# A change to a kernel

A Trainium2 kernel in Tile. Each change is traced through the code before it is run; then its result is given, and at the end why.

## The inputs

From the reference program:

~~~python
D_MODEL = 1024
BATCH = 1
SEQ = 1024
DEPTH = 2
GRID_W = 64
CTX_LEN = 256
W_CONV = D_MODEL
W_LRU = D_MODEL
W_EVEN = W_CONV + W_LRU
N_LRU_HEADS = 8
LRU_HEAD_DIM = W_LRU // N_LRU_HEADS
CONV_WIDTH = 31
CONV_PAD = (15, 15)
SHORT_CONV_WIDTH = 4
SHORT_CONV_PAD = (2, 1)
LRU_C = 8.0
W_POOL = 2 * D_MODEL
POOL_WINDOWS = (2, 4, 8, 16)
N_POOL_GROUPS = len(POOL_WINDOWS)
POOL_GROUP_DIM = W_POOL // N_POOL_GROUPS
N_EVEN = (DEPTH + 1) // 2
N_ODD = DEPTH // 2
RMS_EPS = 1e-6
LN_EPS = 1e-5
kernel_name = "hybrid_conv_rglru_pool_prefix_dit"
_drawn_inputs = setup_inputs
def setup_inputs(seed: int = 0) -> dict:
    key = jax.random.key(seed)
    ks = jax.random.split(key, 32)
    f32 = jnp.float32
    def nrm(k, shape, s):
        return s * jax.random.normal(k, shape, f32)
    ua = jax.random.uniform(ks[20], (N_EVEN, 2, W_LRU), f32, 0.9, 0.999)
    pa = ua ** (1.0 / LRU_C)
    lam = jnp.log(pa) - jnp.log1p(-pa)
    return {
        "x": nrm(ks[0], (BATCH, SEQ, D_MODEL), 1.0),
        "c": nrm(ks[1], (BATCH, D_MODEL), 1.0),
        "ctx": nrm(ks[2], (BATCH, CTX_LEN, D_MODEL), 1.0),
        "c_ctx": nrm(ks[3], (D_MODEL,), 1.0),
        "norm_g": 1.0 + nrm(ks[4], (DEPTH, D_MODEL), 0.1),
        "mod_w": nrm(ks[5], (DEPTH, D_MODEL, 3 * D_MODEL), 0.5 * D_MODEL ** -0.5),
        "mod_b": nrm(ks[6], (DEPTH, 3 * D_MODEL), 0.02),
        "ev_w_in": nrm(ks[7], (N_EVEN, D_MODEL, 3 * W_CONV + 2 * W_LRU), D_MODEL ** -0.5),
        "ev_conv_w": nrm(ks[8], (N_EVEN, CONV_WIDTH, W_CONV), CONV_WIDTH ** -0.5),
        "ev_conv_b": nrm(ks[9], (N_EVEN, W_CONV), 0.02),
        "ev_ln_g": 1.0 + nrm(ks[10], (N_EVEN, W_CONV), 0.1),
        "ev_ln_b": nrm(ks[11], (N_EVEN, W_CONV), 0.02),
        "ev_sconv_w": nrm(ks[12], (N_EVEN, SHORT_CONV_WIDTH, W_LRU), SHORT_CONV_WIDTH ** -0.5),
        "ev_sconv_b": nrm(ks[13], (N_EVEN, W_LRU), 0.02),
        "ev_w_r": nrm(ks[14], (N_EVEN, 2, N_LRU_HEADS, LRU_HEAD_DIM, LRU_HEAD_DIM), LRU_HEAD_DIM ** -0.5),
        "ev_b_r": nrm(ks[15], (N_EVEN, 2, W_LRU), 0.02),
        "ev_w_i": nrm(ks[16], (N_EVEN, 2, N_LRU_HEADS, LRU_HEAD_DIM, LRU_HEAD_DIM), LRU_HEAD_DIM ** -0.5),
        "ev_b_i": nrm(ks[17], (N_EVEN, 2, W_LRU), 0.02),
        "ev_lam": lam,
        "ev_w_out": nrm(ks[18], (N_EVEN, W_EVEN, D_MODEL), W_EVEN ** -0.5),
        "od_w_in": nrm(ks[21], (N_ODD, D_MODEL, 2 * W_POOL), D_MODEL ** -0.5),
        "od_w_grp": nrm(ks[22], (N_ODD, N_POOL_GROUPS, POOL_GROUP_DIM, POOL_GROUP_DIM), POOL_GROUP_DIM ** -0.5),
        "od_scale": 1.0 + nrm(ks[23], (N_ODD, W_POOL), 0.1),
        "od_w_out": nrm(ks[24], (N_ODD, W_POOL, D_MODEL), W_POOL ** -0.5),
        "final_g": 1.0 + nrm(ks[25], (D_MODEL,), 0.1),
    }
def setup_inputs(seed=0):
    import zlib
    import numpy as np
    out = dict(_drawn_inputs(seed))
    spreads = {}
    factors = {'ctx': 9.584,
     'ev_conv_b': 8.0,
     'ev_ln_g': 6.256,
     'ev_ln_b': 32.485,
     'ev_b_r': 51.438,
     'ev_b_i': 25.016,
     'od_scale': 3.492}
    for name, (base, spread) in spreads.items():
        noise = np.random.default_rng([zlib.crc32(name.encode()), seed]).standard_normal(out[name].shape)
        drawn = base * np.exp(spread * noise) if base else spread * noise
        out[name] = __import__('jax').numpy.asarray(drawn.astype(out[name].dtype))
    for name, factor in factors.items():
        out[name] = (out[name] * factor).astype(out[name].dtype)
    return out
~~~

## The kernel

This version passes the check below. Parts that the changes do not touch are left out, as marked.

~~~python
from contextlib import ExitStack
import numpy as np
import concourse.bass as bass
import concourse.tile as tile
from concourse import mybir
from concourse._compat import with_exitstack
F32 = mybir.dt.float32
F32R = mybir.dt.float32r
AF = mybir.ActivationFunctionType
ALU = mybir.AluOpType
PSUM = bass.MemoryType.PSUM
P = 128
S = 1024
C = 256
E = C + S
D = 1024
KT = D // P
H = 512
HALF = (slice(0, H), slice(H, S))
ROW = 64
WINDOWS = (2, 4, 8, 16)
PADW = 8
PW = ROW + 2 * PADW
NR = H // ROW
O_CONVW = 0
O_CONVB = O_CONVW + KT * 31
O_LNG = O_CONVB + KT
O_L4 = O_LNG + KT
O_SCW = O_L4 + KT
O_SCB = O_SCW + KT * 4
O_BR = O_SCB + KT
O_BI = O_BR + 2 * KT
O_LAM = O_BI + 2 * KT
O_NG = O_LAM + 2 * KT
O_MB = O_NG + 2 * KT
O_OS = O_MB + 2 * 3 * KT
O_FG = O_OS + 2 * KT
N_SM = O_FG + KT
BOPS = ("b11", "t2", "b21", "t1", "t3", "t4", "b22")
@with_exitstack
def body(ctx, tc, xT, ctxT, cc, modT, win, gw, wout, wu, grp, wg, wo1, small, edge, ident, outT):
    nc = tc.nc
    mult, add, sub = ALU.mult, ALU.add, ALU.subtract
    base = ctx.enter_context(tc.tile_pool(name="base", bufs=1))
    dpool = ctx.enter_context(tc.tile_pool(name="dpool", bufs=16))
    xpool = ctx.enter_context(tc.tile_pool(name="xpool", bufs=KT))
    wpool = ctx.enter_context(tc.tile_pool(name="wpool", bufs=2))
    tpool = ctx.enter_context(tc.tile_pool(name="tpool", bufs=4))
    apool = ctx.enter_context(tc.tile_pool(name="apool", bufs=2))
    pm = ctx.enter_context(tc.tile_pool(name="pm", bufs=4, space=PSUM))
    pc = ctx.enter_context(tc.tile_pool(name="pc", bufs=2, space=PSUM))
    dram = ctx.enter_context(tc.tile_pool(name="dram", bufs=1, space=bass.MemoryType.DRAM))
    wfold = [dram.tile([4, P, KT, P], F32, tag=f"wfold{g}", name=f"wfold{g}") for g in range(4)]
    yb_raw = [dram.tile([P, S], F32, tag=f"yb_raw{j}", name=f"yb_raw{j}") for j in range(KT)]
    y_raw = [{n: dram.tile([P, 2 * S], F32, tag=f"y_{n}_{p}", name=f"y_{n}_{p}") for n in BOPS} for p in range(2)]
    x1_part = [dram.tile([P, S], F32, tag=f"x1_part{j}", name=f"x1_part{j}") for j in range(KT)]
    def dtile(name, dt=F32):
        return dpool.tile([P, S], dt, tag="d", name=name)
    def xtile(name, dt=F32):
        return xpool.tile([P, S], dt, tag="x", name=name)
    def ttile(name):
        return tpool.tile([P, H], F32, tag="t", name=name)
    def atile(name):
        return apool.tile([P, NR * PW], F32, tag="acc", name=name)
    def psum(name):
        return pm.tile([P, H], F32, tag="mm", name=name)
    def split(src, hi, lo, eng):
        return (nc.scalar.copy(hi, src),
                eng.tensor_tensor(out=lo, in0=src, in1=hi.bitcast(F32), op=sub))
    def wload(src, name, eng, n=D, out=None):
        raw = wpool.tile([P, n], F32, tag="wr", name=f"wr_{name}")
        nc.sync.dma_start(raw, src)
        if out is None:
            hi = wpool.tile([P, n], F32R, tag="wh", name=f"wh_{name}")
            lo = wpool.tile([P, n], F32R, tag="wl", name=f"wl_{name}")
        else:
            hi, lo = out(f"wh_{name}", F32R), out(f"wl_{name}", F32R)
        split(raw, hi, lo, eng)
        return hi, lo
    def mm3(ps, w, xs, cols, ks=KT):
        hi, lo = w
        xh, xl = xs
        for k in range(ks):
            kc = slice(k * P, (k + 1) * P)
            nc.tensor.matmul(ps, hi[:, kc], xh[k][:, cols], start=(k == 0), stop=False)
            nc.tensor.matmul(ps, hi[:, kc], xl[k][:, cols], start=False, stop=False)
            nc.tensor.matmul(ps, lo[:, kc], xh[k][:, cols], start=False, stop=(k == ks - 1))
    sm = base.tile([P, N_SM], F32, name="sm")
    nc.sync.dma_start(sm, small)
    eg = base.tile([P, 4 * 16], F32, name="eg")
    nc.sync.dma_start(eg, edge)
    def col(o, n=1):
        return sm[:, o : o + n]
    ones = base.tile([P, P], F32, name="ones")
    nc.vector.memset(ones, 1.0 / D)
    eps_r = base.tile([P, 1], F32, name="eps_r")
    nc.vector.memset(eps_r, 1e-6)
    eps_l = base.tile([P, 1], F32, name="eps_l")
    nc.vector.memset(eps_l, 1e-5)
    tiny = base.tile([P, 1], F32, name="tiny")
    nc.vector.memset(tiny, 1e-34)
    NL = 2 * KT
    lam = col(O_LAM, NL)
    chalf = base.tile([P, NL], F32, name="chalf")
    cneg = base.tile([P, NL], F32, name="cneg")
    sa = base.tile([P, NL], F32, name="sa")
    sb = base.tile([P, NL], F32, name="sb")
    sz = base.tile([P, NL], F32, name="sz")
    nc.scalar.activation(sa, lam, AF.Abs)
    nc.scalar.activation(sa, sa, AF.Exp, scale=-1.0)
    nc.vector.tensor_scalar(out=sb, in0=sa, scalar1=2.0, scalar2=None, op0=add)
    nc.vector.reciprocal(sb, sb)
    nc.vector.tensor_tensor(out=sz, in0=sa, in1=sb, op=mult)
    nc.vector.tensor_tensor(out=sb, in0=sz, in1=sz, op=mult)
    nc.vector.memset(sa, 1.0 / 17.0)
    for n in range(7, -1, -1):
        nc.vector.tensor_tensor(out=sa, in0=sa, in1=sb, op=mult)
        nc.vector.tensor_scalar(out=sa, in0=sa, scalar1=1.0 / (2 * n + 1), scalar2=None, op0=add)
    nc.vector.tensor_tensor(out=sa, in0=sa, in1=sz, op=mult)
    nc.vector.tensor_scalar(out=sb, in0=lam, scalar1=-1.0, scalar2=0.0, op0=mult, op1=ALU.max)
    nc.vector.scalar_tensor_tensor(out=sa, in0=sa, scalar=2.0, in1=sb, op0=mult, op1=add)
    nc.vector.tensor_scalar(out=chalf, in0=sa, scalar1=4.0, scalar2=None, op0=mult)
    nc.vector.tensor_scalar(out=cneg, in0=sa, scalar1=-8.0, scalar2=None, op0=mult)
    def rstd(acc, eps, name):
        n = acc.shape[-1]
        ps = pc.tile([P, S], F32, tag="cv", name=f"ms_{name}")
        nc.tensor.matmul(ps[:, :n], ones, acc, start=True, stop=True)
        rt = ttile(f"sq_{name}")
        nc.scalar.activation(rt[:, :n], ps[:, :n], AF.Sqrt, bias=eps)
        nc.vector.reciprocal(acc, rt[:, :n])
    m0 = base.tile([P, 2, 3 * KT], F32, name="m0")
    a0 = base.tile([P, 2, KT], F32, name="a0")
    m1 = base.tile([P, 1, 3 * KT], F32, name="m1")
    a1 = base.tile([P, 1, KT], F32, name="a1")
    def mod_tile(t, l, m, raw, vecs, junk):
        for i, vec in enumerate(vecs):
            nc.vector.scalar_tensor_tensor(out=junk, in0=raw, scalar=1.0, in1=vec,
                                           op0=mult, op1=mult, accum_out=t[:, i, m : m + 1])
        n = len(vecs)
        v = t[:, :n, m]
        nc.vector.tensor_tensor(out=v, in0=v, in1=col(O_MB + l * 3 * KT + m).to_broadcast([P, n]), op=add)
    def mod_scale(t, a, l, k):
        n = t.shape[1]
        nc.vector.scalar_tensor_tensor(out=a[:, :, k], in0=t[:, :, KT + k], scalar=1.0,
                                       in1=col(O_NG + l * KT + k).to_broadcast([P, n]), op0=add, op1=mult)
    def load_c(i, t, part=slice(0, D)):
        nc.sync.dma_start(t, cc[i, part].partition_broadcast(P))
        nc.scalar.activation(t, t, AF.Silu)
    def fold(g, raw_tile, out_tile, g_tile=None, w_tile=None):
        g_tile = g_tile or dtile
        gh, gl = [], []
        for i in range(2):
            raw = raw_tile(f"graw_{g}_{i}")
            nc.sync.dma_start(raw, grp[g, i])
            th = g_tile(f"gh_{g}_{i}", F32R)
            tl = g_tile(f"gl_{g}_{i}", F32R)
            split(raw, th, tl, nc.vector)
            gh += [th[:, 0:H], th[:, H:D]]
            gl += [tl[:, 0:H], tl[:, H:D]]
        yield
        if w_tile is not None:
            ws = [wload(wu[g, kp], f"wu_{g}_{kp}", nc.gpsimd, out=w_tile[kp]) for kp in range(KT // 2)]
            yield
        for kp in range(KT // 2):
            wh, wl = wload(wu[g, kp], f"wu_{g}_{kp}", nc.gpsimd) if w_tile is None else ws[kp]
            o = None
            for s in range(2):
                ps = psum(f"fold_{g}_{kp}_{s}")
                for i in range(4):
                    kc = slice(i * 2 * P + s * P, i * 2 * P + (s + 1) * P)
                    nc.tensor.matmul(ps, wh[:, kc], gh[i], start=(i == 0), stop=False)
                    nc.tensor.matmul(ps, wh[:, kc], gl[i], start=False, stop=False)
                    nc.tensor.matmul(ps, wl[:, kc], gh[i], start=False, stop=(i == 3))
                dst = wfold[g][:, :, 2 * kp : 2 * kp + 2, :]
                if out_tile is None:
                    o = vtile(f"fo_{g}_{kp}_{s}")
                    nc.scalar.copy(o, ps)
                    nc.scalar.dma_start(dst[:, :, s, :].rearrange("m p c -> p m c"),
                                      o.rearrange("p (m c) -> p m c", c=P))
                    continue
                if s == 0:
                    o = out_tile(f"fo_{g}_{kp}")
                nc.scalar.copy(o.rearrange("p (m s c) -> p s m c", s=2, c=P)[:, s],
                               ps.rearrange("p (m c) -> p m c", c=P))
            if out_tile is not None:
                nc.sync.dma_start(dst.rearrange("m p s c -> p m (s c)"),
                                  o.rearrange("p (m c) -> p m c", c=2 * P))
            yield
    cpool = tc.alloc_tile_pool(name="cpool", bufs=1)
    cL = cpool.tile([P, D], F32, name="cL")
    hh, hl, ch, cl = [], [], [], []
    with ExitStack() as sctx:
        fpool = sctx.enter_context(tc.tile_pool(name="fpool", bufs=3))
        mpool = sctx.enter_context(tc.tile_pool(name="mpool", bufs=4))
        spool = sctx.enter_context(tc.tile_pool(name="spool", bufs=1))
        def rawm(name):
            return mpool.tile([P, D], F32, tag="m", name=name)
        def fo_tile(name):
            return fpool.tile([P, D], F32, tag="fo", name=name)
        folds = (u for g in range(2) for u in fold(g, rawm, fo_tile))
        def fold_some(n):
            for _ in range(n):
                next(folds, None)
        cC = spool.tile([P, D], F32, name="cC")
        cx = [spool.tile([P, D], F32, name=f"cx_{i}") for i in range(2)]
        xs = []
        acc = [atile("ssq0"), atile("ssq1")]
        accc = spool.tile([P, C], F32, name="ssqc")
        def sumsq(acc_, v, n, first, name):
            if first:
                nc.scalar.activation(acc_[:, :n], v, AF.Square)
            else:
                q = ttile(name)
                nc.scalar.activation(q[:, :n], v, AF.Square)
                nc.gpsimd.tensor_tensor(out=acc_[:, :n], in0=acc_[:, :n], in1=q[:, :n], op=add)
        junk = spool.tile([P, D], F32, name="junk")
        def modulation(k):
            for m in (k, KT + k):
                raw = rawm(f"mod0_{m}")
                nc.sync.dma_start(raw, modT[0, m])
                mod_tile(m0, 0, m, raw, (cL, cC), junk)
            mod_scale(m0, a0, 0, k)
        cth = [cpool.tile([P, D], F32R, name=f"cth{i}") for i in range(2)]
        ctl = [cpool.tile([P, D], F32R, name=f"ctl{i}") for i in range(2)]
        def modulate(k):
            t = xs[k]
            for h in range(2):
                nc.vector.tensor_tensor(out=t[:, HALF[h]], in0=t[:, HALF[h]], in1=acc[h][:, :H], op=mult)
            nc.scalar.activation(t, t, AF.Identity, bias=m0[:, 0, k : k + 1], scale=a0[:, 0, k : k + 1])
            th, tl = dtile(f"h0h_{k}", F32R), dtile(f"h0l_{k}", F32R)
            split(t, th, tl, nc.vector)
            hh.append(th)
            hl.append(tl)
            i, q4 = k // 4, k % 4
            cs = slice(q4 * C, (q4 + 1) * C)
            nc.gpsimd.tensor_scalar(out=cx[i][:, cs], in0=cx[i][:, cs], scalar1=a0[:, 1, k : k + 1],
                                    scalar2=m0[:, 1, k : k + 1], op0=mult, op1=add)
            ch.append(cth[i][:, cs])
            cl.append(ctl[i][:, cs])
            if q4 == 3:
                split(cx[i], cth[i], ctl[i], nc.gpsimd)
        fold_some(2)
        load_c(0, cL)
        load_c(1, cC)
        for k in range(KT):
            t = xtile(f"x_{k}")
            nc.sync.dma_start(t, xT[k])
            xs.append(t)
            for h in range(2):
                sumsq(acc[h], t[:, HALF[h]], H, k == 0, f"xsq_{k}_{h}")
            if k % 2:
                modulation(k // 2)
                fold_some(1)
        for h in range(2):
            rstd(acc[h][:, :H], eps_r, f"x{h}")
        for i in range(2):
            nc.sync.dma_start(cx[i].rearrange("p (k n) -> p k n", n=C),
                              ctxT[4 * i : 4 * i + 4].rearrange("k p n -> p k n"))
            for q4 in range(4):
                sumsq(accc, cx[i][:, q4 * C : (q4 + 1) * C], C, i + q4 == 0, f"csq_{i}_{q4}")
        rstd(accc, eps_r, "c")
        for i in range(2):
            v = cx[i].rearrange("p (k n) -> p k n", n=C)
            nc.vector.tensor_tensor(out=v, in0=v, in1=accc.unsqueeze(1).to_broadcast([P, 4, C]), op=mult)
        for k in range(KT):
            if k < KT // 2:
                modulation(KT // 2 + k)
            modulate(k)
            fold_some(1)
    with ExitStack() as actx:
        upool = actx.enter_context(tc.tile_pool(name="upool", bufs=4, reuse_waits="tile"))
        lpool = actx.enter_context(tc.tile_pool(name="lpool", bufs=6, reuse_waits="tile"))
        def utile(name, dt=F32):
            return upool.tile([P, E], dt, tag="u", name=name)
        def ltile(name, dt=F32):
            return lpool.tile([P, E], dt, tag="l", name=name)
        def recurrence(j, uc, gates):
            rs, ius, ats = gates[0::2], gates[1::2], []
            for d in range(2):
                cd = d * KT + j
                at = ltile(f"a{j}_{d}")
                ats.append(at)
                nc.scalar.activation(at, rs[d], AF.Exp, scale=cneg[:, cd : cd + 1])
                th = nc.scalar.activation(rs[d], rs[d], AF.Tanh, scale=chalf[:, cd : cd + 1])
                nc.gpsimd.tensor_tensor(out=ius[d], in0=ius[d], in1=uc, op=mult)
            for d in range(2):
                r, iu, at = rs[d], ius[d], ats[d]
                with tc.issue_after(th.ins):
                    nc.scalar.activation(r, r, AF.Sqrt, bias=tiny)
                nc.gpsimd.tensor_tensor(out=iu, in0=iu, in1=r, op=mult)
                nc.vector.scalar_tensor_tensor(out=iu, in0=at, scalar=1.0, in1=iu, op0=add, op1=mult)
# ... lines 292 to 302 left out
            nc.gpsimd.tensor_tensor(out=hs[:, C:], in0=hs[:, C:], in1=ius[1][:, C:], op=add)
            nc.sync.dma_start(yb_raw[j], hs[:, C:])
            m = 2 * KT + j
            raw = ltile(f"mod0_{m}")
            nc.sync.dma_start(raw[:, :D], modT[0, m])
            mod_tile(m0, 0, m, raw[:, :D], (cL,), raw[:, :D])
        state = None
        us = []
        def project_xb(j):
            w = wload(win[3 * KT + j], f"xb{j}", nc.gpsimd)
            xb = utile(f"xb{j}")
            for h in range(2):
                ps = psum(f"xb{j}_{h}")
                mm3(ps, w, (hh, hl), HALF[h])
                nc.scalar.copy(xb[:, C + h * H : C + (h + 1) * H], ps)
            ps = psum(f"xbc{j}")
            mm3(ps[:, :C], w, (ch, cl), slice(0, C))
            nc.scalar.copy(xb[:, :C], ps[:, :C])
            return xb
        xb = project_xb(0)
        for j in range(KT):
            uc = utile(f"uc{j}")
            nc.scalar.activation(uc, xb, AF.Identity, bias=col(O_SCB + j), scale=col(O_SCW + 4 * j + 2))
            for a, b in ((0, C), (C, E)):
                for k, o in ((0, -2), (1, -1), (3, 1)):
                    lo_, hi_ = a + max(0, -o), b - max(0, o)
                    nc.vector.scalar_tensor_tensor(out=uc[:, lo_:hi_], in0=xb[:, lo_ + o : hi_ + o],
                                                   scalar=col(O_SCW + 4 * j + k), in1=uc[:, lo_:hi_],
                                                   op0=mult, op1=add)
            uh, ul = utile(f"uh{j}", F32R), utile(f"ul{j}", F32R)
            split(uc, uh, ul, nc.gpsimd)
            w = wload(win[KT + j], f"vg{j}", nc.gpsimd)
            sg = []
            for h in range(2):
                ps = psum(f"vg{j}_{h}")
                mm3(ps, w, (hh, hl), HALF[h])
                t = ttile(f"sg{j}_{h}")
                nc.scalar.activation(t, ps, AF.Sigmoid)
                sg.append(t)
            w = wload(win[j], f"va{j}", nc.gpsimd)
            u = xtile(f"u{j}")
            us.append(u)
            for h in range(2):
                ps = psum(f"va{j}_{h}")
                mm3(ps, w, (hh, hl), HALF[h])
                nc.vector.tensor_tensor(out=u[:, HALF[h]], in0=ps, in1=sg[h], op=mult)
            if j > 0:
                recurrence(j - 1, *state)
            if j + 1 < KT:
                xb = project_xb(j + 1)
            gwh, gwl = wload(gw[j], f"gw{j}", nc.gpsimd, n=4 * P)
            gates = []
            for d in range(2):
# ... lines 356 to 368 left out
    d2pool = ctx.enter_context(tc.tile_pool(name="d2pool", bufs=16, reuse_waits="tile"))
    vpool = ctx.enter_context(tc.tile_pool(name="vpool", bufs=2, reuse_waits="tile"))
    def d2tile(name, dt=F32):
        return d2pool.tile([P, S], dt, tag="d2", name=name)
    hpool = ctx.enter_context(tc.tile_pool(name="hpool", bufs=1))
    m1p = hpool.tile([P, 2 * KT, 2], F32, name="m1p")
    cH = hpool.tile([P, H], F32, name="cH")
    def vtile(name):
        return vpool.tile([P, H], F32, tag="v", name=name)
    KH = KT // 2
    def operand(ops, name, alloc, x):
        hi = [alloc(f"{x}_{name}h{i}", F32R) for i in range(2)]
        lo = [alloc(f"{x}_{name}l{i}", F32R) for i in range(2)]
        halves = lambda ts: [t[:, h] for t in ts for h in HALF]
        ops[name] = halves(hi), halves(lo)
    def split_op(ops, name, i, src):
        hi, lo = ops[name]
        return split(src, hi[i], lo[i], nc.gpsimd if i % 2 else nc.vector)
    def block_sums(b11, b12, b21, b22, t3, eng):
        eng.tensor_tensor(out=t3, in0=b22, in1=b12, op=sub)
        eng.tensor_tensor(out=b12, in0=b12, in1=b11, op=sub)
        eng.tensor_tensor(out=b11, in0=b22, in1=b12, op=sub)
        eng.tensor_tensor(out=b21, in0=b11, in1=b21, op=sub)
        return dict(t2=b11, t1=b12, t3=t3, t4=b21, b22=b22)
    loaded = [None]
    def wquad(src, name, ring):
        raw = []
        for i in range(2):
            r = wpool.tile([P, D], F32, tag="wr", name=f"wr_{name}_{i}")
# ... lines 398 to 401 left out
        def op(v, i, eng):
            t = ring(f"wq_{name}_{i}")
            split(v, t[:, HALF[0]], t[:, HALF[1]], eng)
            return t
# ... lines 406 to 418 left out
    def prod(ps, w, op, first, last):
        xh, xl = op
        for k in range(KH):
            hi, lo = w[:, k * P : (k + 1) * P], w[:, H + k * P : H + (k + 1) * P]
            nc.tensor.matmul(ps, hi, xh[k], start=(first and k == 0), stop=False,
                             skip_group_check=not first)
            nc.tensor.matmul(ps, hi, xl[k], start=False, stop=False, skip_group_check=not first)
            mm = nc.tensor.matmul(ps, lo, xh[k], start=False, stop=(k == KH - 1),
                                  skip_group_check=not first)
        return mm
    EVAC = 1000
    def quad(w, name, ops, put, ahead=None):
        p1, p2, p3, p4, p5, p6, p7 = w
        a = psum(f"qa_{name}")
        prod(a, p1, ops["b11"], True, False)
        s1 = ttile(f"s1_{name}")
        with tc.high_priority(offset=EVAC):
            evac_a = nc.scalar.copy(s1, a)
        b = psum(f"qb_{name}")
        prod(b, p6, ops["t2"], True, False)
        s2 = ttile(f"s2_{name}")
        with tc.high_priority(offset=EVAC):
            evac_v = nc.vector.tensor_tensor(out=s2, in0=b, in1=s1, op=add)
        prod(a, p2, ops["b21"], False, True)
        with tc.high_priority(offset=EVAC):
            put(0, 0, a, None, None)
        c = psum(f"qc_{name}")
        prod(c, p5, ops["t1"], True, False)
        s3 = ttile(f"s3_{name}")
        with tc.high_priority(offset=EVAC):
            nc.scalar.copy(s3, c)
        w = None
        if ahead is not None:
            with tc.issue_after(evac_a.ins), tc.issue_after(evac_v.ins):
                w = ahead()
        prod(b, p7, ops["t3"], False, True)
        with tc.high_priority(offset=EVAC):
            nc.vector.tensor_tensor(out=s1, in0=b, in1=s1, op=add)
        with tc.high_priority(offset=EVAC):
            put(1, 1, s3, s1, add)
        d = psum(f"qd_{name}")
        prod(d, p4, ops["t4"], True, True)
        with tc.high_priority(offset=EVAC):
            put(1, 0, s1, d, sub)
        prod(c, p3, ops["b22"], False, True)
        with tc.high_priority(offset=EVAC):
            put(0, 1, s2, c, add)
        return w
    def wr_tile(name):
        return wpool.tile([P, D], F32, tag="wr", name=name)
# ... lines 469 to 471 left out
        th, tl = d2tile(f"ybh{j}", F32R), d2tile(f"ybl{j}", F32R)
# ... lines 473 to 484 left out
    for j0 in range(0, KT, 2):
        acps = []
        for j in (j0, j0 + 1):
            acp = pc.tile([P, S], F32, tag="cv", name=f"conv{j}")
# ... lines 489 to 509 left out
    for h in range(2):
        ps = pc.tile([P, S], F32, tag="cv", name=f"mu{h}")[:, :H]
# ... lines 512 to 535 left out
    def mod_halves():
        for q in range(2):
            load_c(0, cH, HALF[q])
            for k in range(KT):
                for n in (k, KT + k):
# ... lines 541 to 544 left out
                    if q:
                        nc.vector.scalar_tensor_tensor(out=m1[:, 0, n : n + 1], in0=m1p[:, n, 0:1],
                                                       scalar=m1p[:, n, 1:2], in1=col(O_MB + 3 * KT + n),
                                                       op0=add, op1=add)
                if q:
                    mod_scale(m1, a1, 1, k)
                yield
    mods = mod_halves()
    for j in range(KT):
        u = us[j]
        for h in range(2):
            nc.vector.tensor_tensor(out=u[:, HALF[h]], in0=u[:, HALF[h]], in1=lnacc[h][:, :H], op=mult)
        nc.scalar.activation(u, u, AF.Silu, bias=col(O_L4 + j), scale=col(O_LNG + j))
    ya = {}
    for name in BOPS[:4]:
        operand(ya, name, d2tile, "ya")
    kept = {name: [] for name in BOPS[4:]}
    for i in range(KH):
        for j in (i, KH + i):
            w = wload(win[2 * KT + j], f"ga{j}", nc.gpsimd)
            for h in range(2):
                ps = psum(f"ga{j}_{h}")
                mm3(ps, w, (hh, hl), HALF[h])
                nc.scalar.activation(ps, ps, AF.Silu)
                v = us[j][:, HALF[h]]
                nc.vector.tensor_tensor(out=v, in0=v, in1=ps, op=mult)
# ... lines 571 to 573 left out
        split_op(ya, "b21", i, b21)
        t1, t2, t3, t4 = b11, ttile(f"yat2_{i}"), b12, b21
        nc.vector.tensor_tensor(out=t1, in0=b12, in1=b11, op=sub)
        nc.vector.tensor_tensor(out=t3, in0=b22, in1=b12, op=sub)
        nc.vector.tensor_tensor(out=t2, in0=b22, in1=t1, op=sub)
        nc.vector.tensor_tensor(out=t4, in0=t2, in1=b21, op=sub)
        split_op(ya, "t2", i, t2)
        split_op(ya, "t1", i, t1)
        for name, v in zip(BOPS[4:], (t3, t4, b22)):
            kept[name].append(v)
        for _ in range((6, 6, 4, 0)[i]):
            next(mods)
    ring_n = 0
    def ring_w(name):
        nonlocal ring_n
        tag = ("wh", "wl", "d", "d")[ring_n % 4]
        ring_n += 1
        return dtile(name, F32R) if tag == "d" else wpool.tile([P, D], F32R, tag=tag, name=name)
    def wo_weights(m):
        return wquad([wout[m + i, 0] for i in range(2)], f"woa{m}", ring_w)
    def added(gate, m, i, h, x, y, op, dst=None):
        t = vtile(f"xp{m}_{i}_{h}")
        dst = t if dst is None else dst
        nc.sync.dma_start(t, x1_part[m + i][:, HALF[h]])
        if y is not None:
            eng = nc.gpsimd if (i, h) == (1, 1) else nc.vector
            eng.tensor_tensor(out=x, in0=x, in1=y, op=op)
        nc.vector.scalar_tensor_tensor(out=dst, in0=x, scalar=gate[:, 0, 2 * KT + m + i : 2 * KT + m + i + 1],
                                       in1=t, op0=mult, op1=add)
        nc.sync.dma_start(x1_part[m + i][:, HALF[h]], dst)
    w0 = wo_weights(0)
    for name in BOPS[4:]:
# ... lines 606 to 608 left out
    x1 = [None] * KT
    nacc = [atile("n1acc0"), atile("n1acc1")]
    def square_acc(acc_, v, first, name):
        if first:
            nc.scalar.activation(acc_, v, AF.Square)
        else:
            q = ttile(name)[:, : v.shape[-1]]
            nc.scalar.activation(q, v, AF.Square)
            nc.vector.tensor_tensor(out=acc_, in0=acc_, in1=q, op=add)
    def woa(m, w, ahead):
        def put(i, h, x, y, op):
            if (i, h) == (0, 0):
                for q in range(2):
                    x1[m + q] = xtile(f"x1_{m + q}")
            v = x1[m + i][:, HALF[h]]
            added(m0, m, i, h, x, y, op, v)
            square_acc(nacc[h][:, :H], v, (m, i) == (0, h), f"n1q{m}_{i}_{h}")
        return quad(w, f"woa{m}", ya, put, ahead)
    idD = cH[:, :P]
    nc.sync.dma_start(idD, ident)
    def rstd_cols(acc, name):
        n = acc.shape[-1]
        nt = n // P
        ps = pc.tile([P, S], F32, tag="cv", name=f"ms_{name}")
        r = hpool.tile([P, H // P], F32, tag="rc", name=f"rc_{name}")[:, :nt]
        for c in range(nt):
            nc.tensor.matmul(ps[:, c : c + 1], acc[:, c * P : (c + 1) * P], ones[:, 0:1], start=True, stop=True)
        nc.scalar.activation(r, ps[:, :nt], AF.Sqrt, bias=eps_r)
        nc.vector.reciprocal(r, r)
        t = ttile(f"dg_{name}")[:, :n]
        nc.vector.tensor_tensor(out=t.rearrange("p (c t) -> p c t", t=P),
                                in0=idD.unsqueeze(1).to_broadcast([P, nt, P]),
                                in1=r.unsqueeze(2).to_broadcast([P, nt, P]), op=mult)
        nc.tensor.matmul(ps[:, H : H + n], ones, t, start=True, stop=True)
        return ps[:, H : H + n]
    fold2 = fold(2, wr_tile, None, d2tile, [None, None, dtile, dtile])
    fold3 = fold(3, wr_tile, None, d2tile, [dtile] * 4)
    for m in range(0, KT, 2):
        w0 = woa(m, w0, (lambda: wo_weights(m + 2)) if m < KT - 2 else None)
    dsh = hpool.tile([P, KH], F32, name="dsh")
    nc.vector.tensor_tensor(out=dsh, in0=m1[:, 0, KH:KT], in1=m1[:, 0, 0:KH], op=sub)
    rs = [rstd_cols(nacc[h][:, :H], f"n1{h}") for h in range(2)]
    for f in (fold2, fold2, fold3, fold3):
        next(f)
    for f in (fold2, fold3):
        for _ in f:
            pass
    def ring_x(name):
        return xpool.tile([P, S], F32R, tag="x", name=name)
    first_ring = iter(["wh", "wl", "wh", "wl"])
    def ring_first(name):
        tag = next(first_ring, None)
        return dtile(name, F32R) if tag is None else wpool.tile([P, D], F32R, tag=tag, name=name)
    def v_weights(m, ring):
        return wquad([wfold[(m + i) // 4][(m + i) % 4].rearrange("p k c -> p (k c)") for i in range(2)], f"v{m}", ring)
    bx = {}
    def split_x(name, i, src, shift, eng):
        hi, lo = bx[name]
        if shift is None:
            split(src, hi[i], lo[i], eng)
        else:
            nc.scalar.activation(hi[i], src, AF.Identity, bias=shift)
            nc.vector.scalar_tensor_tensor(out=lo[i], in0=src, scalar=shift, in1=hi[i].bitcast(F32), op0=add, op1=sub)
    def scaled(h, k):
        v = x1[k][:, HALF[h]]
        nc.vector.scalar_tensor_tensor(out=v, in0=v, scalar=a1[:, 0, k : k + 1], in1=rs[h], op0=mult, op1=mult)
        return v
    def shift(k):
        return m1[:, 0, k : k + 1]
    for name in ("b11", "b21"):
# ... lines 679 to 682 left out
    for i in range(KH):
        split_x("b11", i, scaled(0, i), shift(i), None)
    wv0 = v_weights(0, ring_first)
    for i in range(KH):
        b11, b21 = x1[i][:, HALF[0]], scaled(0, KH + i)
        split_x("b21", i, b21, shift(KH + i), None)
        b12, b22 = scaled(1, i), scaled(1, KH + i)
        t = block_sums(b11, b12, b21, b22, ttile(f"xt3_{i}"), nc.vector)
        split_x("t2", i, t["t2"], shift(KH + i), None)
        split_x("t1", i, t["t1"], None, nc.gpsimd)
        split_x("t3", i, t["t3"], dsh[:, i : i + 1], None)
        split_x("t4", i, t["t4"], None, nc.gpsimd)
        split_x("b22", i, b22, shift(KH + i), None)
    fin = [None, None]
    def rows(t):
        return t.rearrange("p (r t) -> p r t", t=ROW)
    def pool(m, h, vp):
# ... lines 700 to 720 left out
        nc.vector.tensor_tensor(out=left, in0=left,
                                in1=eg[:, eo : eo + hw].unsqueeze(1).to_broadcast([P, NR, hw]), op=mult)
        if hw > 1:
            right = cur[:, :, PADW + ROW - hw + 1 : PADW + ROW]
            nc.vector.tensor_tensor(out=right, in0=right,
                                    in1=eg[:, eo + 8 : eo + 8 + hw - 1].unsqueeze(1).to_broadcast([P, NR, hw - 1]),
                                    op=mult)
        inner = cur[:, :, PADW : PADW + ROW]
        token = vp[:, :, PADW : PADW + ROW]
        nc.vector.scalar_tensor_tensor(out=token, in0=inner, scalar=1.0 / win_, in1=token, op0=mult, op1=sub)
    NK = 2 * KT
    ys = [None] * NK
    def y_store(m, name, v):
        part, i = divmod(m // 2, KH)
        nc.sync.dma_start(y_raw[part][name][:, i * H : (i + 1) * H], v)
    def y_blocks(m):
        return [ys[m + q][:, h] for q in range(2) for h in HALF]
    def y_keep(m):
        b11, b12, b21, b22 = y_blocks(m)
        for name, v in (("b11", b11), ("b21", b21), ("b22", b22)):
            y_store(m, name, v)
    def y_sums(m):
        t = block_sums(*y_blocks(m), vtile(f"yt3_{m}"), nc.vector)
        for name in BOPS[1:2] + BOPS[3:6]:
            y_store(m, name, t[name])
    def y_operand(ops, part, name, raw_tile, alloc):
        hi, lo = [], []
        for q in range(2):
            r = raw_tile(f"yr_{part}_{name}_{q}")
            nc.sync.dma_start(r, y_raw[part][name][:, q * S : (q + 1) * S])
            hi.append(alloc(f"y{part}_{name}h{q}", F32R))
            lo.append(alloc(f"y{part}_{name}l{q}", F32R))
            split(r, hi[q], lo[q], nc.vector if q or name == "b22" else nc.gpsimd)
        halves = lambda ts: [t[:, h] for t in ts for h in HALF]
        ops[name] = halves(hi), halves(lo)
    yops = [{}, {}]
    def y_operands(part, raws, names=BOPS, alloc=None):
        for name in names:
            y_operand(yops[part], part, name, next(raws),
                      alloc or (dtile if name in ("b11", "b21", "t4") else d2tile))
    def wo_ring(tags):
        def ring(name):
            tag = next(tags)
            if tag == "d":
                return dtile(name, F32R)
            if tag == "x":
                return xpool.tile([P, S], F32R, tag="x", name=name)
            return wpool.tile([P, D], F32R, tag=tag, name=name)
        return ring
    def wo1_weights(part, m):
        return wquad([wo1[m + i, part] for i in range(2)], f"wo{part}_{m}", wo1_ring)
    wo1_ring = wo_ring(iter(["x", "x", "x", "wh", "wl", "wh", "wl"] + ["wh", "wl", "d", "d"] * 14))
    vps = []
    for m in range(0, NK, 2):
        wv = wv0 if m == 0 else v_weights(m, ring_x)
        if m == 0:
            for i in range(4):
                vp = wpool.tile([P, D], F32, tag=("wh", "wl")[i % 2], name=f"vp{i}")[:, : NR * PW]
# ... lines 779 to 782 left out
        def to_tokens(i, h, x, y, op):
            if y is None:
                nc.scalar.copy(token[i][h], rows(x))
            else:
                eng = nc.gpsimd if (i, h) == (1, 1) else nc.vector
                eng.tensor_tensor(out=token[i][h], in0=rows(x), in1=rows(y), op=op)
        def to_gate(i, h, x, y, op):
            v = ys[m + i][:, HALF[h]]
            if y is None:
                nc.scalar.activation(v, x, AF.Silu)
            else:
                eng = nc.gpsimd if (i, h) == (1, 1) else nc.vector
                eng.tensor_tensor(out=v, in0=x, in1=y, op=op)
                nc.scalar.activation(v, v, AF.Silu)
# ... lines 797 to 817 left out
        def first_weights():
            w = wo1_weights(0, 0)
            y_operands(0, iter([xtile] * 7), BOPS[4:])
            return w
# ... lines 822 to 828 left out
    GAINED = (1, 2, 3)
    def square_fin(m, h, cols, v):
        first = fin[h] is None
        if first:
            fin[h] = atile(f"fin{h}")
        square_acc(fin[h][:, cols], v, first, f"fq{m}_{h}_{cols.start}")
        if m in GAINED:
            nc.scalar.activation(v, v, AF.Identity, scale=col(O_FG + m))
    for m in range(0, KT, 2):
        def put(i, h, x, y, op):
            added(m1, m, i, h, x, y, op)
            if (m, i, h) == (0, 0, 1):
                y_sums(NK - 2)
        def nxt():
            if m < KT - 2:
                return wo1_weights(0, m + 2)
            w = wo1_weights(1, 0)
            y_operands(1, iter([xtile] * 2), BOPS[5:])
            return w
# ... lines 848 to 854 left out
    def gated(k, v, x):
        return nc.vector.scalar_tensor_tensor(out=v, in0=x, scalar=m1[:, 0, 2 * KT + k : 2 * KT + k + 1],
                                              in1=v, op0=mult, op1=add)
    def x2_load(m):
        with tc.issue_after(loaded[0].ins):
            for k in (m, m + 1):
                x1[k] = (xtile if k < KH else dtile)(f"x2_{k}")
                nc.sync.dma_start(x1[k], x1_part[k])
    x2_load(0)
    for m in range(0, KT - 4, 2):
        def put(i, h, x, y, op):
            v = x1[m + i][:, HALF[h]]
            if y is not None:
                eng = nc.gpsimd if (i, h) == (1, 1) else nc.vector
                eng.tensor_tensor(out=x, in0=x, in1=y, op=op)
            gated(m + i, v, x)
            square_fin(m + i, h, slice(0, H), v)
        def ahead():
            w = wo1_weights(1, m + 2)
            x2_load(m + 2)
            return w
        w = quad(w, f"wo1_{m}", yops[1], put, ahead)
    ops = yops[1]
    def prod_cols(ps, wp, op, first, last, cols):
        xh, xl = op
        return prod(ps[:, cols], wp, ([v[:, cols] for v in xh], [v[:, cols] for v in xl]), first, last)
    after = [None]
    def ordered(f, *args, **kw):
        with ExitStack() as octx:
            if after[0] is not None:
                octx.enter_context(tc.issue_after(after[0].ins))
            after[0] = f(*args, **kw)
    def square(k, cols):
        q = ttile(f"fq{k}_{cols.start}")[:, : cols.stop - cols.start]
        nc.scalar.activation(q, x1[k][:, cols], AF.Square)
        return q
    def fin_add(cols, q):
        h = cols.start // H
        acc_ = fin[h][:, cols.start - h * H : cols.stop - h * H]
        return nc.vector.tensor_tensor(out=acc_, in0=acc_, in1=q, op=add)
    def fin_cols(cols, ps):
        n, h = cols.stop - cols.start, cols.start // H
        off, nt = cols.start - h * H, n // P
        sums = ps[:, :nt]
        for c in range(nt):
            nc.tensor.matmul(sums[:, c : c + 1], fin[h][:, off + c * P : off + (c + 1) * P], ones[:, 0:1],
                             start=True, stop=True)
        r = hpool.tile([P, nt], F32, tag=f"rc_{cols.start}", name=f"rc_{cols.start}")
        nc.scalar.activation(r, sums, AF.Sqrt, bias=eps_r)
        return ps[:, -n:], r
    def fin_root(cols, root, r):
        n = root.shape[-1]
        ordered(nc.vector.reciprocal, r, r)
        t = ttile(f"dg_{cols.start}")[:, :n]
        ordered(nc.vector.tensor_tensor, out=t.rearrange("p (c t) -> p c t", t=P),
                in0=idD.unsqueeze(1).to_broadcast([P, n // P, P]),
                in1=r.unsqueeze(2).to_broadcast([P, n // P, P]), op=mult)
        nc.tensor.matmul(root, ones, t, start=True, stop=True)
        rr = dtile(f"rr_{cols.start}")[:, :n]
        nc.scalar.copy(rr, root)
        return root, rr
# ... lines 916 to 963 left out
    wb, _, _ = last_half0(m, wa, ahead)
    _, mm, after[0] = last_half0(m + 2, wb)
    nc.scalar.activation(dsh[:, 0:1], fin[0][:, 0:1], AF.Sqrt)
    fps = [pc.tile([P, S], F32, tag="cv", name=f"fin_ms{h}") for h in range(2)]
    first, second = slice(H, H + H // 2), slice(H + H // 2, S)
    whole, local = slice(0, H), [slice(0, H // 2), slice(H // 2, H)]
    def product(w, op, c, part, start):
        nonlocal mm
        with tc.issue_after(mm.ins):
            mm = prod_cols(c, w, ops[op], start, not start, part)
    def p5(m, w, c, part, cols):
        product(w[4], "t1", c, part, True)
        s3 = ttile(f"s3_l{m}_{cols.start}")[:, : cols.stop - cols.start]
        nc.scalar.copy(s3, c[:, part])
        ordered(gated, m + 1, x1[m + 1][:, cols], s3)
        return square(m + 1, cols)
    def p3(m, w, c, part, cols):
        product(w[2], "b22", c, part, False)
        ordered(gated, m, x1[m][:, cols], c[:, part])
        return square(m, cols)
    c4, c6 = psum("qc_l"), [psum(f"qc_l{n}") for n in range(2)]
    q5 = p5(m, wa, c4, whole, HALF[1])
    sums0 = fin_cols(HALF[0], fps[0])
# ... lines 987 to 1002 left out
    ordered(fin_add, second, q6[1])
    sums2 = fin_cols(second, psum("fin_ms2"))
    root1 = fin_root(first, *sums1)
    for _ in out0:
# ... lines 1007 to 1009 left out
        for _ in fin_out(cols, *root):
            pass
def layout(i):
    f = lambda a: np.ascontiguousarray(np.asarray(a))
    def cols(w):
        k, m = w.shape
        return w.reshape(k // P, P, m // P, P).transpose(2, 1, 0, 3).reshape(m // P, P, k)
    def vec(v):
        v = np.asarray(v)
        return v.reshape(-1, P).T
    x = np.asarray(i["x"])[0]
    cx = np.asarray(i["ctx"])[0]
    mw = np.asarray(i["mod_w"])
    w_in = np.asarray(i["ev_w_in"])[0]
    w_out = np.asarray(i["ev_w_out"])[0]
    od_in = np.asarray(i["od_w_in"])[0]
    od_grp = np.asarray(i["od_w_grp"])[0]
    od_out = np.asarray(i["od_w_out"])[0]
    w_r, w_i = np.asarray(i["ev_w_r"])[0], np.asarray(i["ev_w_i"])[0]
    conv_w = np.asarray(i["ev_conv_w"])[0]
    sconv_w = np.asarray(i["ev_sconv_w"])[0]
    gates = np.stack([w_r[0], w_r[1], w_i[0], w_i[1]])
    gates = gates.transpose(1, 2, 0, 3).reshape(KT, P, 4 * P)
    wu = od_in[:, : 2 * D]
    wu = wu.reshape(4, 2 * P, 4, 4, P).transpose(2, 0, 4, 3, 1)
    wu = wu.reshape(4, 4, P, 4 * 2 * P)
    grp = od_grp.reshape(4, 2, 2, P, H).transpose(0, 1, 3, 2, 4).reshape(4, 2, P, 2 * H)
    wout = np.stack([cols(w_out[:D]), cols(w_out[D:])], axis=1)
    od_out = od_out.reshape(2, KT // 2, 2, P, D).transpose(0, 2, 1, 3, 4).reshape(2, D, D)
    wo1 = np.stack([cols(od_out[0]), cols(od_out[1])], axis=1)
    small = np.concatenate([
        conv_w.reshape(31, KT, P).transpose(2, 1, 0).reshape(P, KT * 31),
        vec(i["ev_conv_b"]), vec(i["ev_ln_g"]), vec(i["ev_ln_b"]),
        sconv_w.reshape(4, KT, P).transpose(2, 1, 0).reshape(P, KT * 4),
        vec(i["ev_sconv_b"]), vec(i["ev_b_r"]), vec(i["ev_b_i"]), vec(i["ev_lam"]),
        vec(i["norm_g"]), vec(i["mod_b"]), vec(i["od_scale"]), vec(i["final_g"]),
    ], axis=1)
    edge = np.ones((4, 16), np.float32)
    for g, w in enumerate(WINDOWS):
        for t in range(w // 2):
            edge[g, t] = w / (t + w // 2)
        for q in range(w // 2 - 1):
            t = ROW - w // 2 + 1 + q
            edge[g, 8 + q] = w / (ROW - t + w // 2)
    edge = np.tile(edge.reshape(1, 64), (P, 1))
    return {
        "xT": f(x.T.reshape(KT, P, S)),
        "ctxT": f(cx.T.reshape(KT, P, C)),
        "cc": f(np.stack([np.asarray(i["c"])[0], np.asarray(i["c_ctx"])])),
        "modT": f(mw.transpose(0, 2, 1).reshape(2, 3 * KT, P, D)),
        "win": f(cols(w_in)),
        "gw": f(gates),
        "wout": f(wout),
        "wu": f(wu),
        "grp": f(grp),
        "wg": f(cols(od_in[:, 2 * D :])),
        "wo1": f(wo1),
        "small": f(small),
        "edge": f(edge),
        "ident": np.eye(P, dtype=np.float32) * np.float32(D),
    }
def kernel(**inputs):
    import concourse.bacc as bacc
    from concourse.bass_utils import run_bass_kernel_spmd
    nc = bacc.Bacc("TRN2", target_bir_lowering=False, num_devices=1)
    arrays, args = layout(inputs), []
    for name, a in arrays.items():
        args.append(nc.dram_tensor(name, a.shape, mybir.dt.from_np(a.dtype), kind="ExternalInput").ap())
    args.append(nc.dram_tensor("outT", (KT, P, S), F32, kind="ExternalOutput").ap())
    with tile.TileContext(nc, schedule_with_timeline_sim=True) as tc:
        body(tc, *args)
    r = run_bass_kernel_spmd(nc, [arrays], core_ids=[0])
    out = np.asarray(r.results[0]["outT"])
    return np.ascontiguousarray(out.reshape(D, S).T).reshape(1, S, D)
~~~

## The check

Each version is built for the chip and then run in the instruction-level simulator with its race detector on. The run must end, and the outputs must be finite and agree with the reference within bounds. A version can fail by a data race, a semaphore race, a deadlock, NaN or inf, wrong values, a read of memory that it has not written, or a refusal by the build. The simulator fills memory that was never written with NaN and refuses most reads of bytes that still belong to an earlier tile. Tile gives a tile its slot at its first write; tiles of one tag take their slots in the order in which the code first writes them, while other ready work may be reordered; a deadlock over slots is found when the kernel is built.

## Change 1, to the kernel above

~~~diff
--- before.py
+++ after.py
@@ -38,7 +38,7 @@
 N_SM = O_FG + KT
 BOPS = ("b11", "t2", "b21", "t1", "t3", "t4", "b22")
 @with_exitstack
-def body(ctx, tc, xT, ctxT, cc, modT, win, gw, wout, wu, grp, wg, wo1, small, edge, ident, outT):
+def body(ctx, tc, xT, ctxT, cc, ccol, modT, modW, win, gw, wout, wu, grp, wg, wo1, small, edge, ident, outT):
     nc = tc.nc
     mult, add, sub = ALU.mult, ALU.add, ALU.subtract
     base = ctx.enter_context(tc.tile_pool(name="base", bufs=1))
@@ -123,11 +123,26 @@
     nc.vector.tensor_scalar(out=cneg, in0=sa, scalar1=-8.0, scalar2=None, op0=mult)
     def rstd(acc, eps, name):
         n = acc.shape[-1]
-        ps = pc.tile([P, S], F32, tag="cv", name=f"ms_{name}")
+        ps = psum(f"ms_{name}")
         nc.tensor.matmul(ps[:, :n], ones, acc, start=True, stop=True)
         rt = ttile(f"sq_{name}")
         nc.scalar.activation(rt[:, :n], ps[:, :n], AF.Sqrt, bias=eps)
         nc.vector.reciprocal(acc, rt[:, :n])
+    def rstd_cols(acc, name, idD, rpool):
+        n = acc.shape[-1]
+        nt = n // P
+        ps = pc.tile([P, S], F32, tag="cv", name=f"ms_{name}")
+        r = rpool.tile([P, H // P], F32, tag="rc", name=f"rc_{name}")[:, :nt]
+        for c in range(nt):
+            nc.tensor.matmul(ps[:, c : c + 1], acc[:, c * P : (c + 1) * P], ones[:, 0:1], start=True, stop=True)
+        nc.scalar.activation(r, ps[:, :nt], AF.Sqrt, bias=eps_r)
+        nc.vector.reciprocal(r, r)
+        t = ttile(f"dg_{name}")[:, :n]
+        nc.vector.tensor_tensor(out=t.rearrange("p (c t) -> p c t", t=P),
+                                in0=idD.unsqueeze(1).to_broadcast([P, nt, P]),
+                                in1=r.unsqueeze(2).to_broadcast([P, nt, P]), op=mult)
+        nc.tensor.matmul(ps[:, H : H + n], ones, t, start=True, stop=True)
+        return ps[:, H : H + n]
     m0 = base.tile([P, 2, 3 * KT], F32, name="m0")
     a0 = base.tile([P, 2, KT], F32, name="a0")
     m1 = base.tile([P, 1, 3 * KT], F32, name="m1")
@@ -222,13 +237,37 @@
             mod_scale(m0, a0, 0, k)
         cth = [cpool.tile([P, D], F32R, name=f"cth{i}") for i in range(2)]
         ctl = [cpool.tile([P, D], F32R, name=f"ctl{i}") for i in range(2)]
+        idx = spool.tile([P, P], F32, name="idx")
+        ccv = spool.tile([P, KT, 2], F32, name="ccv")
+        def mod_rows():
+            pst = psum("modt")
+            for j in range(2):
+                ps = psum(f"modr_{j}")
+                for q in range(KT // 2):
+                    raw = rawm(f"modw_{j}_{q}")
+                    nc.sync.dma_start(raw, modW[j, q])
+                    for k in range(2):
+                        nc.tensor.matmul(ps[:2], ccv[:, 2 * q + k], raw[:, HALF[k]],
+                                         start=(q + k == 0), stop=(q == KT // 2 - 1 and k == 1))
+                row = ttile(f"modrow_{j}")[:2]
+                nc.scalar.copy(row, ps[:2])
+                for e in range(KT // 2):
+                    m = j * KT + KT // 2 + e
+                    v = pst[:, 2 * m : 2 * m + 2]
+                    nc.tensor.matmul(v, row[:, e * P : (e + 1) * P], idx[:2, :2], start=True, stop=True)
+                    nc.vector.scalar_tensor_tensor(out=m0[:, :, m], in0=v, scalar=1.0 / D,
+                                                   in1=col(O_MB + m).to_broadcast([P, 2]), op0=mult, op1=add)
+            for k in range(KT // 2, KT):
+                mod_scale(m0, a0, 0, k)
         def modulate(k):
             t = xs[k]
+            shift = m0[:, 0, k : k + 1]
             for h in range(2):
-                nc.vector.tensor_tensor(out=t[:, HALF[h]], in0=t[:, HALF[h]], in1=acc[h][:, :H], op=mult)
-            nc.scalar.activation(t, t, AF.Identity, bias=m0[:, 0, k : k + 1], scale=a0[:, 0, k : k + 1])
+                nc.vector.scalar_tensor_tensor(out=t[:, HALF[h]], in0=t[:, HALF[h]], scalar=a0[:, 0, k : k + 1],
+                                               in1=rx[h], op0=mult, op1=mult)
             th, tl = dtile(f"h0h_{k}", F32R), dtile(f"h0l_{k}", F32R)
-            split(t, th, tl, nc.vector)
+            nc.scalar.activation(th, t, AF.Identity, bias=shift)
+            nc.vector.scalar_tensor_tensor(out=tl, in0=t, scalar=shift, in1=th.bitcast(F32), op0=add, op1=sub)
             hh.append(th)
             hl.append(tl)
             i, q4 = k // 4, k % 4
@@ -242,17 +281,24 @@
         fold_some(2)
         load_c(0, cL)
         load_c(1, cC)
+        nc.sync.dma_start(ccv, ccol)
+        nc.scalar.activation(ccv, ccv, AF.Silu)
+        nc.sync.dma_start(idx, ident)
         for k in range(KT):
             t = xtile(f"x_{k}")
             nc.sync.dma_start(t, xT[k])
             xs.append(t)
             for h in range(2):
                 sumsq(acc[h], t[:, HALF[h]], H, k == 0, f"xsq_{k}_{h}")
+            if k % 4 == 1:
+                fold_some(1)
             if k % 2:
                 modulation(k // 2)
-                fold_some(1)
-        for h in range(2):
-            rstd(acc[h][:, :H], eps_r, f"x{h}")
+        rx = [rstd_cols(acc[h][:, :H], f"x{h}", idx, spool) for h in range(2)]
+        mod_rows()
+        fold_some(1)
+        for k in range(KT // 2):
+            modulate(k)
         for i in range(2):
             nc.sync.dma_start(cx[i].rearrange("p (k n) -> p k n", n=C),
                               ctxT[4 * i : 4 * i + 4].rearrange("k p n -> p k n"))
@@ -262,11 +308,11 @@
         for i in range(2):
             v = cx[i].rearrange("p (k n) -> p k n", n=C)
             nc.vector.tensor_tensor(out=v, in0=v, in1=accc.unsqueeze(1).to_broadcast([P, 4, C]), op=mult)
-        for k in range(KT):
-            if k < KT // 2:
-                modulation(KT // 2 + k)
+        fold_some(1)
+        for k in range(KT // 2, KT):
             modulate(k)
             fold_some(1)
+        fold_some(20)
     with ExitStack() as actx:
         upool = actx.enter_context(tc.tile_pool(name="upool", bufs=4, reuse_waits="tile"))
         lpool = actx.enter_context(tc.tile_pool(name="lpool", bufs=6, reuse_waits="tile"))
@@ -626,28 +672,13 @@
         return quad(w, f"woa{m}", ya, put, ahead)
     idD = cH[:, :P]
     nc.sync.dma_start(idD, ident)
-    def rstd_cols(acc, name):
-        n = acc.shape[-1]
-        nt = n // P
-        ps = pc.tile([P, S], F32, tag="cv", name=f"ms_{name}")
-        r = hpool.tile([P, H // P], F32, tag="rc", name=f"rc_{name}")[:, :nt]
-        for c in range(nt):
-            nc.tensor.matmul(ps[:, c : c + 1], acc[:, c * P : (c + 1) * P], ones[:, 0:1], start=True, stop=True)
-        nc.scalar.activation(r, ps[:, :nt], AF.Sqrt, bias=eps_r)
-        nc.vector.reciprocal(r, r)
-        t = ttile(f"dg_{name}")[:, :n]
-        nc.vector.tensor_tensor(out=t.rearrange("p (c t) -> p c t", t=P),
-                                in0=idD.unsqueeze(1).to_broadcast([P, nt, P]),
-                                in1=r.unsqueeze(2).to_broadcast([P, nt, P]), op=mult)
-        nc.tensor.matmul(ps[:, H : H + n], ones, t, start=True, stop=True)
-        return ps[:, H : H + n]
     fold2 = fold(2, wr_tile, None, d2tile, [None, None, dtile, dtile])
     fold3 = fold(3, wr_tile, None, d2tile, [dtile] * 4)
     for m in range(0, KT, 2):
         w0 = woa(m, w0, (lambda: wo_weights(m + 2)) if m < KT - 2 else None)
     dsh = hpool.tile([P, KH], F32, name="dsh")
     nc.vector.tensor_tensor(out=dsh, in0=m1[:, 0, KH:KT], in1=m1[:, 0, 0:KH], op=sub)
-    rs = [rstd_cols(nacc[h][:, :H], f"n1{h}") for h in range(2)]
+    rs = [rstd_cols(nacc[h][:, :H], f"n1{h}", idD, hpool) for h in range(2)]
     for f in (fold2, fold2, fold3, fold3):
         next(f)
     for f in (fold2, fold3):
@@ -1056,7 +1087,9 @@
         "xT": f(x.T.reshape(KT, P, S)),
         "ctxT": f(cx.T.reshape(KT, P, C)),
         "cc": f(np.stack([np.asarray(i["c"])[0], np.asarray(i["c_ctx"])])),
+        "ccol": f(np.stack([np.asarray(i["c"])[0], np.asarray(i["c_ctx"])]).reshape(2, KT, P).transpose(2, 1, 0)),
         "modT": f(mw.transpose(0, 2, 1).reshape(2, 3 * KT, P, D)),
+        "modW": f(mw[0].reshape(KT // 2, 2, P, 3, 2, H)[:, :, :, :2, 1].transpose(3, 0, 2, 1, 4).reshape(2, KT // 2, P, D)),
         "win": f(cols(w_in)),
         "gw": f(gates),
         "wout": f(wout),
~~~

### Trace

**Step 1: the diff, hunk by hunk.**
- Signature: `ccol` follows `cc`, `modW` follows `modT`.
- `rstd` takes its PSUM tile from `psum` (tag "mm", 4 slots of one bank) rather than from `pc` (tag "cv", 2 slots of two banks).
- `rstd_cols` moves up and gains `idD` and `rpool`.
- New tiles `idx` [128,128] and `ccv` [128,8,2] in `spool`, and new `mod_rows` for modulation columns m = 4..7 and 12..15.
- `modulate` reads `rx[h]` (PSUM) and folds the shift into the hi/lo split.
- Phase order: `rx`, `mod_rows`, one fold step, `modulate(0..3)`, then the `cx` loads, `rstd(accc)`, the `cx` multiply, one fold step, `modulate(4..7)`, `fold_some(20)`.
- The later `rstd_cols` definition goes; its call passes `idD, hpool`.
- `layout` adds `ccol` and `modW`.

**Step 2: argument order.** `kernel` appends arguments in dict order: xT, ctxT, cc, ccol, modT, modW, win. That is the parameter order of `body`.

**Step 3: layout of the new weights.** Does `modW[j, q]` hold the right block? `mw[0]` is [1024, 3072], reshaped to (4,2,128,3,2,512). `[:, :, :, :2, 1]` leaves (4,2,128,2,512), and `transpose(3,0,2,1,4)` gives (j,q,p,k,col). So `raw[:, HALF[k]]` holds input rows (2q+k)·128+p and output columns j·1024+512 onward. `ccv[:, 2 * q + k]` holds c at the same rows for both vectors. For j=0, e=0, m=4 and the column is 512; for j=1, e=3, m=15 and the column is 1920. The indices agree.

**Step 4: matmuls in `mod_rows`.** `ps[:2]` is [2,512], one bank, started only at q=k=0 and stopped at q=3, k=1. The second product has lhsT `row[:, e*P:(e+1)*P]` [2,128] and rhs `idx[:2, :2]`, giving [128,2]. `idx` is 1024·I, and `scalar=1.0 / D` removes that factor. Each `v` group is a single start/stop matmul. A later start in the bank clears bits and not data, as the Trainium skill says under PSUM, so earlier columns stay readable. The DVE operation has one PSUM input. `mod_scale` for k=4..7 reads columns 12..15, written by j=1. Nothing wrong here.

**Step 5: PSUM slots.** `rx` keeps both "cv" slots through `modulate(7)`. Could `rstd(accc)` wait on them for ever? It now does `ps = psum(f"ms_{name}")`, from the other pool, so no. In `mod_rows` the "mm" tiles are `modr_0`, `modt` and `modr_1`: at most three live of four. The banks total 4 + 2·2 = 8, as before.

**Step 6: `rstd_cols` early.** `ps[:, c]` gets the column sums divided by D in the first bank. `r` is [128,4]; the diagonal tile times `ones` gives the broadcast reciprocal root in `ps[:, H:]`. `idx` is loaded by `nc.sync.dma_start(idx, ident)` before this use. The two `rc` tiles share one spool slot; the first is last read while `dg_x0` is built, before the second is written.

**Step 7: SBUF space.** In bytes: base about 3276, dpool 65536, xpool 32768, wpool 24576, tpool 8192, apool 5120, cpool 20480, fpool 12288, mpool 16384, spool 17408 + 592. The total is about 206620 against about 212,800. It fits with about 6 KiB over.

**Step 8: "d" slots and fold steps.** Each fold yields five times. Steps 1 to 4 come by k=5, step 5 after `mod_rows`. `modulate(0..3)` takes 8 tiles beside fold 0's 4. Step 6 takes 4 for fold 1, making 16 first writes. `modulate(4)` and `modulate(5)` reuse fold 0's four. `modulate(6)` then asks for two more while 12 h-tiles and fold 1's 4 are live, and fold 1's steps 9 and 10 stand later in the code. Is that a cycle? Those steps take only "wr", "wh", "wl", "mm" and "fo" tiles, and `modulate(6)` and `modulate(7)` claim none of those tags. The remaining fold work does not depend on `modulate(6)`, so it can be scheduled ahead and release the slots. No cycle is shown.

**Step 9: the arithmetic of `modulate`.** t·a0·rx is formed first. `th` is the rounded t+shift, and `tl` is (t+shift) − th. `rx[h]` is the only PSUM input. The result equals the earlier one up to rounding.

**Step 10: the context half of `modulate`.** The hunks leave these lines in the function: `nc.gpsimd.tensor_scalar(out=cx[i][:, cs], in0=cx[i][:, cs], scalar1=a0[:, 1, k : k + 1], ...)`, then at q4 == 3 `split(cx[i], cth[i], ctl[i], nc.gpsimd)`. Who writes `cx[0]` before `modulate(0)` now? Its only loader is `nc.sync.dma_start(cx[i].rearrange(...), ctxT[4 * i : 4 * i + 4]...)`, and the new order puts it after `for k in range(KT // 2): modulate(k)`.

First trip, k=0: i=0, cs = 0:256; Pool reads `cx[0][:, 0:256]`, which nothing has written. k=1 and k=2 do the same at 256:512 and 512:768. At k=3, cs = 768:1024, and then `split` copies all of `cx[0]` into `cth[0]` and `ctl[0]`.

Only afterwards does the DMA fill `cx[0]`. Dependencies follow code order, so Tile keeps that DMA behind the earlier accesses and cannot move it in front to cure the read.

`cx[1]` is sound: it is loaded, scaled by `accc`, then used by `modulate(4..7)`.

**Step 11: does another writer rescue it?** `sumsq(accc, ...)` and the multiply by `accc` touch `cx[0]` after its load, but `cth[0]` is never recomputed. `ch` entries 0..3 stay slices of `cth[0]`, and `project_xb` multiplies them in `mm3(ps[:, :C], w, (ch, cl), slice(0, C))`. Were the read let through, the NaN fill would enter `xb[:, :C]` and the recurrence.

**Step 12: remaining places.** The later `rstd_cols` call keeps tag "rc" in hpool. `fold_some(20)` only drains an exhausted generator, since step 10 of the folds falls in trip k=7. The left-out parts (`recurrence`, `wquad` and others) do not bear on this.

**Step 13: weighing.** The slot pressure at `modulate(6)` resolves through reordering and is at most a possibility. The read of `cx[0]` in `modulate(0)` happens on every schedule, before any load of that tile. The forecast is a refusal for reading memory that was never written; NaN further on would be its consequence.

Verdict before the run: it reads memory that it has not written, or goes out of bounds (chance of passing: 3 in 100).

### Result

The version read memory that it had not written, or went out of bounds.

~~~text
RuntimeError: Attempt to read data for sbuf tensor cx_0_178 (id: 23) accessed memory that's uninitialized
~~~

## Trying a fix

Step 10 found this fault: `cx_0_178` in the message is `cx[0]`, read on Pool in `modulate(0)` before its DMA. A repair must defer the context half until `cx` is loaded and scaled by `accc`. Hoisting the loads would instead undo the new order.

~~~diff
--- before.py
+++ after.py
@@ -271,4 +271,5 @@
             hh.append(th)
             hl.append(tl)
+        def modulate_ctx(k):
             i, q4 = k // 4, k % 4
             cs = slice(q4 * C, (q4 + 1) * C)
@@ -309,7 +310,10 @@
             v = cx[i].rearrange("p (k n) -> p k n", n=C)
             nc.vector.tensor_tensor(out=v, in0=v, in1=accc.unsqueeze(1).to_broadcast([P, 4, C]), op=mult)
+        for k in range(KT // 2):
+            modulate_ctx(k)
         fold_some(1)
         for k in range(KT // 2, KT):
             modulate(k)
+            modulate_ctx(k)
             fold_some(1)
         fold_some(20)
~~~

Every read of `cx` now follows its load and the multiply by `accc`. `ch` and `cl` still receive entries 0 to 7 in order, and `cth[0]` is split after its fourth quarter. No tile is added, so the space total stands. The main risk is the slot pressure of step 8: `modulate(6)` waits for fold 1's four "d" tiles, whose last uses stand later in the code. Those uses need no tile behind `modulate(6)`, so a pass is likelier. Chance of passing: 82 in 100.

The patched version passed the check.

The run confirms that the deferred context half removes the read; it was not run on a chip. The patch cures the fault, adds no wait beyond the data's own, and gives up only the early context work for k=0 to 3. "Every read of `cx` now follows its load and the multiply by `accc`" is too wide: the `sumsq(accc, ...)` reads precede the multiply, rightly. The pass also settles the slot risk for the build.

## Why change 1 failed

The rule is the check's: most reads of never-written memory are refused, and this read of `cx[0]` on Pool is one of them. In the passing kernel the load, `rstd(accc, ...)` and the multiply by `accc` all stood before the one loop that calls `modulate(k)`, which protected these lines.

A chip would be harmed too (not run): `cth[0]` is never rebuilt, so `mm3(ps[:, :C], w, (ch, cl), slice(0, C))` would multiply values made from stale bytes for half of the context features.

The trace in hindsight. Step 10 decided it, by asking who writes `cx[0]` before `modulate(0)`; step 11 showed that no later line rebuilds `cth[0]`. Recounted: the space sum is about 206620 of about 212,800 bytes, each of the two folds yields five times, and at `modulate(6)` the 16 "d" slots hold 12 h-tiles and fold 1's four. Step 8 closed the slot question on reordering; the patched version has the same "d" tile order and built, which settles that doubt for the build. The same pass settles for the simulator the new `mod_rows`, the earlier `rstd_cols` and the argument order. Step 12 said that left-out lines do not bear on this; the print does not show that, but the patched version passed, and the patch touches none of them.

To carry over. When a loop call is moved ahead of a load, list every tile that the called function reads, not only the one the move was made for, and find the writer of each before its first read.
